# A change to a kernel

A Trainium2 kernel in raw Bass. Each change is traced through the code before it is run; then its result is given, and at the end why.

## The inputs

From the reference program:

~~~python
D_MODEL = 2048
BATCH = 1
SEQ = 256
DEPTH = 1
ATTN_WIDTH = D_MODEL // 2
HEAD_DIM_ATTN = 128
N_HEADS_ATTN = ATTN_WIDTH // HEAD_DIM_ATTN
DILATION_PATTERNS = ((128, 1), (512, 4), (2048, 16))
RET_WIDTH = D_MODEL // 2
N_HEADS_RET = 4
RET_V_DIM = RET_WIDTH // N_HEADS_RET
RET_QK_DIM = RET_V_DIM // 2
RET_CHUNK = 128
MIX_WIDTH = ATTN_WIDTH + RET_WIDTH
IN_SPLIT_SIZES = (ATTN_WIDTH, ATTN_WIDTH, ATTN_WIDTH, ATTN_WIDTH,
                  N_HEADS_RET * RET_QK_DIM, N_HEADS_RET * RET_QK_DIM, RET_WIDTH, RET_WIDTH)
IN_PROJ_WIDTH = sum(IN_SPLIT_SIZES)
IN_SPLIT_IDX = tuple(int(i) for i in np.cumsum(IN_SPLIT_SIZES)[:-1])
NORM_EPS = 1e-6
MASK_VALUE = -1e30
DEPTH_2 = 2
N_A = DEPTH_2 // 2
N_B = DEPTH_2 - N_A
A_QK_DIM = 128
A_V_DIM = 2 * A_QK_DIM
A_HEADS = D_MODEL // A_V_DIM
A_WIDTH = A_HEADS * A_V_DIM
B_HEAD_DIM = 128
B_HEADS = D_MODEL // B_HEAD_DIM
B_WIDTH = B_HEADS * B_HEAD_DIM
BLOCK = 128
NEG = -1e30
EPS = 1e-5
_drawn_inputs = setup_inputs
def setup_inputs(seed=0):
    out = dict(first_inputs(seed))
    for name, value in second_inputs(seed + 1).items():
        if name != "x":
            out[name + "_2"] = value
    return out
def setup_inputs(seed=0):
    import zlib
    import numpy as np
    out = dict(_drawn_inputs(seed))
    spreads = {}
    factors = {'norm_gain': 8.0,
     'b_ada': 3.62,
     'final_gain': 2.694,
     'b_mod_2': 5.839,
     'a_lam_k2_2': 8.0,
     'a_subln_g_2': 8.0,
     'kv_b_mod_2': 8.0}
    for name, (base, spread) in spreads.items():
        noise = np.random.default_rng([zlib.crc32(name.encode()), seed]).standard_normal(out[name].shape)
        drawn = base * np.exp(spread * noise) if base else spread * noise
        out[name] = __import__('jax').numpy.asarray(drawn.astype(out[name].dtype))
    for name, factor in factors.items():
        out[name] = (out[name] * factor).astype(out[name].dtype)
    return out
~~~

## The kernel

This version passes the check below. Parts that the changes do not touch are left out, as marked.

~~~python
import math
from contextlib import ExitStack
import numpy as np
import concourse.bass as bass
from concourse import mybir
F32 = mybir.dt.float32
F32R = mybir.dt.float32r
ALU = mybir.AluOpType
ACT = mybir.ActivationFunctionType
P = 128
D = 2048
SEQ = 256
TT = SEQ // P
KT = D // P
CHUNK = 512
STEP_KT = 2
STEPS = KT // STEP_KT
# ... lines 18 to 24 stand in the diff
RET_HEADS = 4
DIFF_HEADS = 8
FOX_HEADS = 16
HEAD = 128
# ... lines 29 to 45 left out
STEP_AT = [{h: s for s, h in enumerate(STEP_HALVES)}] + 2 * [{2 * s: s for s in range(1, 19)}]
# ... lines 47 to 95 left out
WEIGHT_CHUNKS = sum(n for _, _, n, _ in WEIGHT_RUNS)
# ... lines 97 to 106 left out
def gemv_steps(pair):
    n = PAIR_TILES.get(pair, 0)
    first = HEAD_TILES + sum(k for p, k in PAIR_TILES.items() if p < pair)
    if pair == 4:
        return [(h, first + i) for i, h in enumerate((0, 1, 3, 4, 6, 9, 10))]
    begin, end = {3: (0, 16), 5: (0, 15), 8: (1, 9), 18: (1, 9), 22: (0, 7), 9: (6, 16), 19: (5, 16)}.get(pair, (1, 14))
    return [(begin + i * ((end - begin) / n), first + i) for i in range(n)]
def evac_at(pair):
    return 4 * (pair - sum(p < pair for p in UNIT_PAIRS))
def units_before(pair):
    return UNITS_OF_PAIR * sum(p < pair for p in UNIT_PAIRS)
# ... lines 118 to 123 left out
def rounds_at(pair, h):
# ... lines 125 to 127 left out
    if pair in TURN_ENDS and h == TURN_END_AT:
        return [(TURN_ENDS[pair], r) for r in range(GATED_ROUNDS, TURNS)]
# ... lines 130 to 195 left out
def two_blocks(nc, a, out):
# ... lines 197 to 217 left out
    HEAD_ROOTS = {key: n for n, key in enumerate(k for k in ROOTS if k[0] == "head")}
    ROOTS = {key: n for n, key in enumerate(ROOTS)}
    with ExitStack() as ctx:
# ... lines 221 to 224 left out
        def sem(name):
            return ctx.enter_context(nc.semaphore(name))
        resid = sb("resid", [P, TT, D])
        act_parts = sb("act_parts", [P, KT, 2, SEQ], F32R)
        act_hi, act_lo = act_parts[:, :, 0], act_parts[:, :, 1]
        with nc.sbuf_tensor("late_hi", [P, COVER - LEAD, STEP_KT, CHUNK], F32R) as late_hi, \
                nc.sbuf_tensor("rest_of_q_and_k", [P, (2 * TT - 1) * D], F32), \
                nc.sbuf_tensor("early_hi", [P, LEAD, STEP_KT, CHUNK], F32R) as early_hi:
            pass
        area = sb("area", [P, 3, TT, D])
        Q, K, V = 0, 1, 2
        heads = area[:].rearrange("p w t (u n) -> p w (t u) n", n=SEQ)
        w_hi = sb("w_hi", [P, LEAD, STEP_KT, CHUNK], F32R)
        with nc.sbuf_tensor("raw", [P, SLOTS, STEP_KT, CHUNK], F32) as raw:
            pass
        w_lo = sb("w_lo", [P, SLOTS, STEP_KT, CHUNK], F32R)
        gw = sb("gw", [P, GEMV_RING, D])
        c_act = sb("c_act", [P, D])
# ... lines 243 to 275 left out
        side = sb("side", [P, 2, CHUNK])
        banks = [psum(f"bank{i}", [P, CHUNK]) for i in range(8)]
        acc_banks, t_bank, s_banks, o_bank = banks[0:4], banks[4], banks[5:7], banks[7]
        ident_landed = sem("ident_landed")
        vecs_landed = sem("vecs_landed")
        c_landed = [sem(f"c_landed{i}") for i in range(2)]
        decays_landed = sem("decays_landed")
        lambda_landed = sem("lambda_landed")
        forget_landed = sem("forget_landed")
        bias_first = sem("bias_first")
        x_landed = [sem(f"x_landed{tt}") for tt in range(TT)]
        raw_landed = [sem(f"raw_landed{i}") for i in range(SLOTS)]
        gw_landed = [sem(f"gw_landed{i}") for i in range(HEAD_RING)]
        rows_landed = sem("rows_landed")
        bias_landed = [sem(f"bias_landed{i}") for i in range(2)]
        stored = sem("stored")
        hi_ready = sem("hi_ready")
        lo_ready = sem("lo_ready")
        half_used = sem("half_used")
# ... lines 295 to 302 left out
        head_kept = sem("head_kept")
# ... lines 304 to 310 left out
        gemv_used = sem("gemv_used")
# ... lines 312 to 324 left out
        unit_kept = sem("unit_kept")
        dve_chain = sem("dve_chain")
        consts_ready = sem("consts_ready")
# ... lines 328 to 333 stand in the diff
        sigmoid_to_dve = sem("sigmoid_to_dve")
        lam_products = sem("lam_products")
        lam_exped = sem("lam_exped")
# ... lines 337 to 351 left out
        def spare(n):
            return probs[:, n % 3 * CHUNK:(n % 3 + 1) * CHUNK]
# ... lines 354 to 359 left out
            if isinstance(value, int) and value <= 0:
                return
            eng.wait_ge(s, value)
# ... lines 363 to 368 stand in the diff
            return decay_table(h + 1) if h + 1 < RET_HEADS else side[:, 1]
        def q_cols(layer, u):
            if is_ret(layer, u):
                return 1024 + (u - DIL_HEADS) * WIDE
            return u * HEAD
        def k_src(layer, u, tt):
            if is_ret(layer, u):
                c = q_cols(layer, u) + HEAD
                return area[:, Q, tt, c:c + HEAD]
            return area[:, K, tt, u * HEAD:(u + 1) * HEAD]
# ... lines 379 to 387 left out
            return probs[:, s * w:(s + 1) * w]
        def blocks(layer):
            return ((0, 256), (256, 512)) if layer == 0 else ((0, 128), (128, 384))
        def row_of(v):
            return v.rearrange("(a n) -> a n", a=1).broadcast_to([P, v.shape[0]])
        def row_slot(g):
            return g % HEAD_RING if g < 3 * HEAD_RING else g % GEMV_RING
        def row_before(g):
            return next((f for f in range(g - 1, -1, -1) if row_slot(f) == row_slot(g)), None)
        def gemv_slot(g):
            i = row_slot(g)
            if i < GEMV_RING:
                dst = gw[:, i].rearrange("p (t n) -> p t n", t=TT)
            else:
                dst = area[:, (K, V)[i - GEMV_RING], :, 1024:2048]
            return dst, gw_landed[i], 16 * sum(row_slot(f) == i for f in range(g + 1))
        def mod_at(g):
            return (g % 2, g // 2) if g < HEAD_TILES else (g // KT, g % KT)
        ret_qk = area[:, Q, :, 1024:2048].rearrange("p t (h c e) -> p t c h e", c=2, e=HEAD)
        def part(q, tt):
            if q in (6, 7):
                return area[:, K, tt, 1024 + (q - 6) * CHUNK:1024 + (q - 5) * CHUNK]
            which, col = (V, 1024 + (q - 8) * CHUNK) if q >= 8 else (q // 2, q % 2 * CHUNK)
            return area[:, which, tt, col:col + CHUNK]
        def part_scale(q):
            return QK_SCALE if q in (0, 1, 7) else 1.0
        def turn_bank(m, r):
            return banks[4 + r % TURN_BANKS]
        def row_places(layer):
            return area[:, K, 1], area[:, Q, 1]
        def y_place(layer):
            return V if layer else Q
# ... lines 420 to 432 left out
        MOD_SRC = ([(a["t_ada"], D * i) for i in range(3)] + [(a["t_mod0"], D * i) for i in range(3)]
                   + [(a["t_kv_mod"], D * i) for i in range(2)] + [(a["t_mod1"], D * i) for i in range(3)])
        DECAY_LOADS, DECAY_LOADS_AT, BIAS_LOADS_AT = 4, 60, 56
        gate_rows = nc.dram_tensor("gate_rows", (3, D), F32, kind="Internal").ap()
        forget_sums = nc.dram_tensor("forget_sums", (FOX_HEADS, 384), F32, kind="Internal").ap()
# ... lines 438 to 446 stand in the diff
                            (side[:, 0], a["t_fwd"]), (side[:, 1], a["t_bwd"]))[n]
                sp.dma_start(dst, src).then_inc(decays_landed, 16)
            def load_step(row, j):
                sp.dma_start(raw[:, j % SLOTS].rearrange("p k n -> p (k n)"), w_steps[bass.ds(row, P), :]
# ... lines 451 to 457 stand in the diff
                load_step(k * P, k)
                if k == DECAY_LOADS_AT:
                    sp.wait_ge(head_lo, KT)
                if 0 <= k - DECAY_LOADS_AT < DECAY_LOADS:
                    decay_load(k - DECAY_LOADS_AT)
                if 0 <= k - BIAS_LOADS_AT < 2:
                    i = k - BIAS_LOADS_AT
                    sp.dma_start(bias[:, i], a["t_dil"][i]).then_inc(bias_first, 16)
            with sp.Fori(0, WEIGHT_CHUNKS) as i:
                for j in range(STEPS):
                    k = FRONT_STEPS + j
                    sp.wait_ge(half_used, i * STEPS + (k - SLOTS + 1))
                    load_step(i * (STEPS * P) + k * P, j)
            for n in range(2 * TT):
                tt, cols = n // 2, slice(n % 2 * D // 2, (n % 2 + 1) * D // 2)
                sp.wait_ge(resid_ready, 2 * TT + n + 1)
                sp.dma_start(out[0, tt * P:(tt + 1) * P, cols], resid[:, tt, cols]).then_inc(stored, 16)
            sp.wait_ge(stored, 16 * 2 * TT)
        @block.gpsimd
        def _(pool):
            pool.memset(minus_half[:], -0.5).then_inc(consts_ready, 1)
            def load(g):
                dst, landed, _ = gemv_slot(g)
                if row_before(g) is not None:
                    pool.wait_ge(gemv_used, row_before(g) + 1)
                if g == 3 * KT + GEMV_RING - 1:
                    pool.wait_ge(gemv_used, 3 * KT)
                    pool.dma_start(c_act[:], row_of(a["c_2"][0])).then_inc(c_landed[1], 16)
                b, k = mod_at(g)
                src, row = MOD_SRC[b]
                pool.dma_start(dst, src[row + k * P:row + (k + 1) * P].rearrange("p (t n) -> p t n", t=TT)
                               ).then_inc(landed, 16)
                if b - 1 in GATES and k == GEMV_RING - 1:
# ... lines 491 to 495 left out
            def inverse_root(key):
# ... lines 497 to 503 left out
                elif key[0] == "x":
                    pool.wait_ge(consts_ready, 1)
                    pool.wait_ge(x_squared, TT)
                    nc.gpsimd.tensor_scalar(mean_sq[:], square_sums[:], 1.0 / D, NORM_EPS,
# ... lines 508 to 523 left out
            def loads_after(pair):
                steps = gemv_steps(pair)
                for h in range(PAIR_STEPS):
                    if steps_of(pair, h):
                        layer, s = steps_of(pair, h)
                        if root_at(layer, s) is not None:
                            inverse_root(("head", layer, root_at(layer, s)))
                    for i, (at, g) in enumerate(steps):
                        if h <= at < h + 1 and g + GEMV_RING < MODS * KT:
                            if pair in NORM_PAIR and i == max(len(steps) - GEMV_RING, 0):
                                inverse_root(("norm", NORM_PAIR.index(pair), 0))
                                pool.wait_ge(raw_landed[LEAD - 1], 16 * (2 * pair + 3))
                            load(g + GEMV_RING)
                    if steps_of(pair, h):
                        layer, s = steps_of(pair, h)
                        if layer == 2 and 2 <= s + 1 < UNITS[2]:
                            mask_row(s + 1)
                if pair == ATTENTION_PAIR[2] - 1:
                    mask_row(0)
                    mask_row(1)
            pool.wait_ge(x_landed[0], 16)
# ... lines 545 to 551 stand in the diff
                loads_after(p)
                if p == max(PAIR_TILES):
                    store_gate(2)
                if p in NORM_PAIR:
                    inverse_root(("norm", NORM_PAIR.index(p), 1))
                if p == PAIRS - 1:
                    for tt in range(TT):
                        inverse_root(("norm", 2, tt))
# ... lines 560 to 576 stand in the diff
                        held = in_bank_before(n, q, later)
                        if held and held[1]:
                            pe.wait_ge(evacuated, 2 * (CLOSED[1].index(held[0]) + 1))
# ... lines 580 to 582 left out
                for i, (q, kt) in enumerate(FRONT[n]):
# ... lines 584 to 588 left out
                    for tt in range(TT):
                        dst = banks[2 * bank_of(q, later) + tt][:]
                        hi = act_hi[:, kt, tt * P:(tt + 1) * P]
                        lo = act_lo[:, kt, tt * P:(tt + 1) * P]
                        nc.tensor.matmul(dst, hi, w_hi[:, n % LEAD, i], start=(kt == first), stop=False)
                        nc.tensor.matmul(dst, hi, w_lo[:, n % SLOTS, i], start=False, stop=False)
                        last = nc.tensor.matmul(dst, lo, w_hi[:, n % LEAD, i], start=False, stop=(kt == stop - 1))
                last.then_inc(half_used, 1)
            def turn_round(m, src, r):
                wait(pe, turned_lo, TURNS * (m - 1) + (r - TURN_BANKS + 1 if r >= TURN_BANKS else 0))
# ... lines 599 to 616 left out
            def unit_half(p, h):
# ... lines 618 to 625 left out
                for k in range(UNIT_KT):
                    kt = UNIT_KT * a + k
                    cols = slice(k * P, (k + 1) * P)
                    if kt == 0:
                        nc.tensor.matmul(bank[:], hi[:, cols], act_parts[:, kt].rearrange("p b t -> p (b t)"),
                                         start=True, stop=False)
                    last = nc.tensor.matmul(bank[:, 0:SEQ], lo[:, cols], act_hi[:, kt], start=False, stop=False)
                    if kt:
                        last = nc.tensor.matmul(bank[:], hi[:, cols], act_parts[:, kt].rearrange("p b t -> p (b t)"),
# ... lines 635 to 641 left out
            def tile_products(c, j, k, tt, w=None):
                kt = STEP_KT * j + k
                w = w_hi[:, j % LEAD] if w is None else w
                dst = acc_banks[2 * c + tt][:]
                hi = act_hi[:, kt, tt * P:(tt + 1) * P]
                lo = act_lo[:, kt, tt * P:(tt + 1) * P]
                nc.tensor.matmul(dst, hi, w[:, k], start=(kt == 0), stop=False)
                nc.tensor.matmul(dst, hi, w_lo[:, j % SLOTS, k], start=False, stop=False)
                return nc.tensor.matmul(dst, lo, w[:, k], start=False, stop=(kt == KT - 1))
# ... lines 651 to 686 left out
            def tile_round(m, i):
                tt, q = TILE_ROUNDS[i]
                wait(pe, turned_lo, TURNS * (m - 1) + (i - TURN_BANKS + 1 if i >= TURN_BANKS else 0))
                for k in range(4):
                    kt = 4 * q + k
                    last = nc.tensor.transpose(turn_bank(m, i)[:, k * P:(k + 1) * P],
                                               resid[:, tt, kt * P:(kt + 1) * P], ident[:])
                last.then_inc(turned, 1)
            def normed_pair(m, layer):
                p = TURN_PAIR[m]
                done = TURNS * (m - 1)
# ... lines 698 to 733 left out
                for h in range(COVER, PAIR_STEPS):
                    if h < STEPS:
                        pe.wait_ge(turned_hi, done + TURNS)
                        pe.wait_ge(turned_lo, done + TURNS)
                    half(p, h)
            def turn_rounds(p, h):
                for m, r in rounds_at(p, h):
                    layer = {1: 0, 3: 1, 6: 2}.get(m)
                    if layer is None:
# ... lines 743 to 745 left out
                        turn_round(m, resid, r)
# ... lines 747 to 751 left out
                    pe.wait_ge(gated, 8 * layer + TT * (2 * r * P // CHUNK + 1))
                    turn_round(m, area[:, y_place(layer)], r)
            def begun_pair(p):
                m = TURN_PAIR.index(p)
                for h in range(PAIR_STEPS):
                    if p in UNIT_PAIRS and h in (0, 2):
                        pe.wait_ge(turned_hi, TURNS * (m - 1) + (h + 2) * TURNS // 4)
                        pe.wait_ge(turned_lo, TURNS * (m - 1) + (h + 2) * TURNS // 4)
                    elif p not in UNIT_PAIRS and h < STEPS:
                        pe.wait_ge(turned_hi, TURNS * (m - 1) + h + 1)
                        pe.wait_ge(turned_lo, TURNS * (m - 1) + h + 1)
# ... lines 763 to 782 left out
            def scores_step(layer, s):
                units, u0 = UNITS[layer], UNIT0[layer]
                if layer == 0 and s < units:
# ... lines 786 to 789 left out
                    for tt in range(TT):
                        nc.tensor.transpose(t_bank[:, tt * P:(tt + 1) * P], area[:, Q, tt, c:c + HEAD], ident[:])
# ... lines 792 to 795 left out
                if 0 <= s - 1 < units:
# ... lines 797 to 800 left out
                    else:
                        pe.wait_ge(unit_kept, FIRST_Q_UNIT[layer] + u + 1)
                        q, k = heads[:, Q, u], heads[:, K, u]
# ... lines 804 to 809 left out
                    else:
                        for tt, (c0, c1) in enumerate(blocks(layer)):
# ... lines 812 to 814 left out
            def values_step(layer, s):
                units, u0, o0 = UNITS[layer], UNIT0[layer], OUT0[layer]
                if has_probs(layer, s - 2):
# ... lines 818 to 824 left out
                    for tt, (c0, c1) in enumerate(blocks(layer)):
# ... lines 826 to 830 left out
                if 0 <= s - 3 < units and out_of(layer, s - 3) is not None:
# ... lines 832 to 845 left out
                    for tt in range(TT):
                        keys = TT if layer == 0 else tt + 1
                        for j in range(keys):
                            at = j * SEQ + tt * P if layer == 0 else (tt if j == 0 else 2) * P
                            last = nc.tensor.matmul(o_bank[:, tt * w:(tt + 1) * w], pt[:, at:at + P],
                                                    area[:, V, j, c:c + w], start=(j == 0), stop=(j == keys - 1))
                    last.then_inc(weighed, 1)
            def forget_scores():
                pe.wait_ge(forget_split, 2)
                pe.wait_ge(t_free, T[("forget_rows",)])
                dst = t_bank[0:FOX_HEADS, 0:SEQ]
                for kt in range(KT):
                    nc.tensor.matmul(dst, wf_hi[:, kt], act_hi[:, kt], start=(kt == 0), stop=False)
                    nc.tensor.matmul(dst, wf_lo[:, kt], act_hi[:, kt], start=False, stop=False)
                    last = nc.tensor.matmul(dst, wf_hi[:, kt], act_lo[:, kt], start=False, stop=(kt == KT - 1))
                last.then_inc(t_ready, 1)
            def forget_turn():
                pe.wait_ge(forget_copied, 1)
                pe.wait_ge(t_free, T[("forget",)])
                for tt in range(TT):
                    last = nc.tensor.transpose(t_bank[:, tt * FOX_HEADS:(tt + 1) * FOX_HEADS],
                                               side[0:FOX_HEADS, 0, tt * P:(tt + 1) * P],
# ... lines 868 to 903 left out
            attention_pair(25)
            attention_pair(26)
            begun_pair(27)
# ... lines 907 to 913 stand in the diff
                act.wait_ge(raw_landed[j % SLOTS], landed)
                wait(act, half_used, half + (1 - LEAD))
                nc.scalar.copy(w_hi[:, b], raw[:, j % SLOTS]).then_inc(hi_ready, 1)
# ... lines 917 to 920 left out
            def decay_powers(n):
# ... lines 922 to 925 left out
                nc.scalar.activation(decay_table(n), side[:, 0], ACT.Exp, scale=decay[:, n:n + 1])
                nc.scalar.activation(decay_other(n), side[:, 1], ACT.Exp,
# ... lines 928 to 934 left out
            def silu_gate(layer):
                def copy_out(i, p0, c):
                    if p0 == GATE_PAIR[0]:
                        act.wait_ge(decay_used, RET_HEADS)
                    for tt in range(TT):
                        wait(act, gated, i * 4 + (8 * layer + 4 * (p0 - GATE_PAIR[layer]) + 2 * c + tt - 1))
                        nc.scalar.activation(side[:, tt], acc_banks[2 * c + tt][:], ACT.Silu).then_inc(evacuated, 1)
                return copy_out
            def split_early(p, h):
                act.wait_ge(raw_landed[h], 16 * (2 * p + 1))
                nc.scalar.copy(early_hi[:, h], raw[:, h]).then_inc(hi_ready, 1)
            def split_late(p, n):
                act.wait_ge(raw_landed[COVER + n], 16 * (2 * p + 2))
                nc.scalar.copy(late_hi[:, n], raw[:, COVER + n]).then_inc(hi_ready, 1)
            def square_chunk(n):
                act.wait_ge(summed, TT * (n + 1))
                for tt in range(TT):
                    wait(act, chunk_squared, TT * n + tt)
                    nc.scalar.activation(probs_t[:, 0], resid[:, tt, n * CHUNK:(n + 1) * CHUNK], ACT.Square,
                                         accum_out=chunk_squares[:, tt, n:n + 1]).then_inc(chunk_squared, 1)
            def tile_round(m, n, i, shift):
                tt, q = TILE_ROUNDS[i]
                layer = n - 1
                if i in BY_HALVES:
                    for n2 in range(2):
                        act.wait_ge(tile_shifted, 2 * (len(BY_HALVES) * layer + BY_HALVES.index(i)) + n2 + 1)
                        kt = 4 * q + 2 * n2
                        nc.scalar.copy(act_hi[:, kt:kt + 2, tt * P:(tt + 1) * P],
                                       side[:, tt, n2 * SEQ:(n2 + 1) * SEQ].rearrange("p (k t) -> p k t", k=2)
                                       ).then_inc(turned_hi if n2 else first_hi, 1)
                    return
                act.wait_ge(turned, TURNS * (m - 1) + i + 1)
                act_at = BY_ACT.index(i)
                if act_at >= 3:
                    act.wait_ge(turned_lo, TURNS * (m - 1) + BY_ACT[act_at - 3] + 1)
# ... lines 970 to 979 left out
            def turn_tiles(m, n, shift):
                act.wait_ge(scales_ready, n)
                def split(j):
                    k = PAIR_STEPS * TURN_PAIR[m] + j
                    act.wait_ge(raw_landed[j], 16 * (k // SLOTS + 1))
# ... lines 985 to 1000 left out
            def last_pair(p):
                for h in range(STEPS - LEAD):
                    chunk_halves(0, 2, 2 * p, [h + LEAD])
                for j in range(STEPS):
                    act.wait_ge(raw_landed[j], 16 * (2 * p + 2))
# ... lines 1006 to 1066 left out
            def plain_round(m, r):
                act.wait_ge(turned, TURNS * (m - 1) + r + 1)
                nc.scalar.copy(act_hi[:, 2 * r:2 * r + 2], banks[4 + r % TURN_BANKS][:].rearrange(
                    "p (k t) -> p k t", k=2)).then_inc(turned_hi, 1)
            def turn_round(m, n, r, shift):
                act.wait_ge(turned, TURNS * (m - 1) + r + 1)
# ... lines 1073 to 1078 left out
            def gate_rows_of(layer):
                act.wait_ge(weighed, OUT0[layer] + OUTS[layer])
                act.wait_ge(gate_stored, 16 * (layer + 1))
                act.dma_start(area[:, K, 0], row_of(gate_rows[layer])).then_inc(gate_landed, 16)
            def norm_rows(layer):
                gain, shift = row_places(layer)
                act.wait_ge(weighed, OUT0[layer] + OUTS[layer])
                act.dma_start(gain, row_of(a["final_gain"] if layer == 0 else a["ln_g_2"][layer - 1])
                              ).then_inc(rows_landed, 16)
                if layer:
                    act.dma_start(shift, row_of(a["ln_b_2"][layer - 1])).then_inc(rows_landed, 16)
# ... lines 1090 to 1096 left out
            def exp_step(layer, s):
                units, u0, o0 = UNITS[layer], UNIT0[layer], OUT0[layer]
                if 0 <= s - 1 < units and not is_ret(layer, s - 1):
# ... lines 1100 to 1106 left out
                    for tt, (c0, c1) in enumerate(blocks(layer)):
# ... lines 1108 to 1140 left out
            def load_row(u):
                act.wait_ge(forget_stored, 32)
                act.dma_start(forget_bias(u), row_of(forget_sums[u])).then_inc(row_landed[u % 2], 16)
            def sigmoid_exp(n, cols):
                act.wait_ge(sigmoid_to_act, 2 * n + 1)
                nc.scalar.activation(ls[:, 2, 0:cols], ls[:, 1, 0:cols], ACT.Exp).then_inc(sigmoid_to_dve, 1)
            def sigmoid_ln(n, cols):
                act.wait_ge(sigmoid_to_act, 2 * n + 2)
                nc.scalar.activation(ls[:, 4, 0:cols], ls[:, 3, 0:cols], ACT.Ln).then_inc(sigmoid_to_dve, 1)
            def lambda_loads():
                act.wait_ge(turned_lo, TURNS * 2)
                for n, name in enumerate(("a_lam_q1_2", "a_lam_q2_2", "a_lam_k1_2", "a_lam_k2_2")):
                    act.dma_start(probs[:, n * HEAD:(n + 1) * HEAD], row_of(a[name][0])).then_inc(lambda_landed, 16)
                act.dma_start(subln[:], row_of(a["a_subln_g_2"][0])).then_inc(lambda_landed, 16)
            def forget_loads():
                act.wait_ge(weighed, OUT0[1] + OUTS[1])
                act.dma_start(w_forget.rearrange("p k n -> p (k n)"), a["t_forget"]).then_inc(forget_landed, 16)
                act.dma_start(b_forget[:], row_of(a["kv_b_f_2"])).then_inc(forget_landed, 16)
                act.dma_start(neg_upto[:], a["t_neg_upto"]).then_inc(forget_landed, 16)
            def silu_of_c(n):
# ... lines 1161 to 1174 stand in the diff
                                     scale=scale, bias=shift).then_inc(head_hi, 1)
                wait(act, head_lo, kt - 1)
                nc.scalar.activation(side[:, kt % 2, 0:SEQ].rearrange("p (t n) -> p t n", t=TT), src, ACT.Identity,
                                     scale=scale, bias=shift).then_inc(head_shifted, 1)
            def head_step(n):
                split_high(n, n, 16 * (n // SLOTS + 1))
# ... lines 1181 to 1199 stand in the diff
            def front():
                for m in range(2, FRONT_STEPS + LEAD):
                    n = m - LEAD
# ... lines 1203 to 1208 left out
                    head_step(m)
# ... lines 1210 to 1212 left out
                    if at == C_AT:
                        silu_of_c(2)
# ... lines 1215 to 1219 left out
            def keep_at(which, first, scale=1.0, col=0):
                return keep(lambda i, p0, c, tt: area[:, which, tt, bass.ds(
                    i * (2 * CHUNK) + (col + (2 * (p0 - first) + c) * CHUNK), CHUNK)], scale)
# ... lines 1223 to 1231 left out
            pair(0, 9, keep_at(V, 9))
            pair(0, 10, keep_at(V, 9))
# ... lines 1234 to 1247 left out
            pair(0, 19, keep_at(V, 19))
            pair(0, 20, None)
            pair(0, 21, None)
            pair(0, 22, keep_at(V, 21))
# ... lines 1252 to 1262 left out
        def _(dve):
# ... lines 1264 to 1286 left out
            def gemv_step(g):
                b, k = mod_at(g)
                w, landed, count = gemv_slot(g)
                dve.wait_ge(silu_ready, 1 if b <= ADA_GATE else 2)
                dve.wait_ge(landed, count)
                nc.vector.tensor_tensor_reduce(out=w, in0=w, in1=c_act[:].rearrange("p (t n) -> p t n", t=TT),
                                               scale=1.0, scalar=0.0, op0=ALU.mult,
                                               op1=ALU.add, accum_out=products[:, b, k:k + 1]
                                               ).then_inc(gemv_used, 1)
            def head_finish(kt):
                dve.wait_ge(gemv_used, 2 * kt + 2)
# ... lines 1298 to 1305 left out
            def head_low(kt):
                dve.wait_ge(head_hi, kt + 1)
                dve.wait_ge(head_shifted, kt + 1)
# ... lines 1309 to 1315 stand in the diff
                dve.wait_ge(root_ready, 1)
                nc.vector.tensor_scalar(area[:, Q, 1], resid[:, 1], rstd[:, 1:2], None, ALU.mult
                                        ).then_inc(xhat_ready, 1)
# ... lines 1319 to 1328 left out
            def add_part(n):
                for q in closed_at(n, 1):
                    dve.wait_ge(half_used, n + 1)
                    dve.wait_ge(parted, 2 * (CLOSED[0].index(q) + 1))
                    for tt in range(TT):
                        dst, bank = part(q, tt), banks[2 * bank_of(q, 1) + tt][:]
                        first = part(q, tt)
                        if q in (6, 7):
                            dst = ret_qk[:, tt, q - 6]
                            first, bank = (a.rearrange("p (h e) -> p h e", e=HEAD) for a in (first, bank))
                        nc.vector.scalar_tensor_tensor(out=dst, in0=bank, scalar=part_scale(q), in1=first,
# ... lines 1340 to 1370 left out
            def finish_mod(b):
                dve.wait_ge(gemv_used, KT * (b + 1))
                nc.vector.tensor_tensor(mod[:, b], products[:, b], vecs[:, VEC_BIAS + KT * b:VEC_BIAS + KT * (b + 1)],
                                        ALU.add).then_inc(mod_ready, 1)
            def gate_y(layer):
                heads = ((4, 8, 10, 12), (2, 4, 6, 8), (4, 8, 12, 16))[layer]
                def take(i, p0, c):
                    p1 = p0 - GATE_PAIR[layer]
                    dve.wait_ge(finished, OUT0[layer] + heads[2 * p1 + c])
                    for tt in range(TT):
                        y = area[:, y_place(layer), tt, bass.ds(i * (2 * CHUNK) + (2 * p1 + c) * CHUNK, CHUNK)]
                        dve.wait_ge(evacuated, evac_at(p0) + 2 * c + tt + 1)
                        nc.vector.tensor_tensor(y, y, side[:, tt], ALU.mult).then_inc(gated, 1)
# ... lines 1384 to 1389 left out
            def chunk_cols(layer, p0, c):
                n = 2 * (p0 - OUT_PAIR[layer]) + c
                return slice(n * CHUNK, (n + 1) * CHUNK)
            def gate_chunk(layer, p0, c):
                dve.wait_ge(half_used, PAIR_STEPS * p0 + STEPS * (c + 1))
                dve.wait_ge(gate_landed, 16 * (layer + 1))
                for tt in range(TT):
                    nc.vector.tensor_tensor(side[:, tt], acc_banks[2 * c + tt][:],
                                            area[:, K, 0, chunk_cols(layer, p0, c)], ALU.mult).then_inc(evacuated, 1)
            def sum_chunk(layer, p0, c):
                n = 2 * (p0 - OUT_PAIR[layer]) + c
                cols = chunk_cols(layer, p0, c)
                for tt in range(TT):
                    x = resid[:, tt, cols]
                    dve.wait_ge(evacuated, evac_at(p0) + 2 * c + tt + 1)
                    nc.vector.scalar_tensor_tensor(out=x, in0=x, scalar=DN_ALPHA if layer else 1.0, in1=side[:, tt],
# ... lines 1406 to 1408 left out
                for tt in range(TT):
                    dve.wait_ge(summed, 8 * layer + 2 * n + tt + 1)
                    nc.vector.bn_stats(stats[:, tt, n], resid[:, tt, cols]).then_inc(measured, 1)
            def last_pair(p0):
                c = 1
                first_col = slice(D - 2 * CHUNK, D - CHUNK)
# ... lines 1415 to 1425 left out
                for tt in range(TT):
                    nc.vector.tensor_tensor(side[:, tt], acc_banks[tt][:], area[:, K, 0, first_col], ALU.mult
                                            ).then_inc(evacuated, 1)
                low(LEAD + 1)
                for tt in range(TT):
                    dve.wait_ge(evacuated, base + tt + 1)
                    nc.vector.scalar_tensor_tensor(out=resid[:, tt, first_col], in0=resid[:, tt, first_col],
                                                   scalar=DN_ALPHA, in1=side[:, tt], op0=ALU.mult, op1=ALU.add
                                                   ).then_inc(summed, 1)
                low(LEAD + 2)
                for tt in range(TT):
                    dve.wait_ge(summed, 8 * 2 + 4 + tt + 1)
                    nc.vector.bn_stats(stats[:, tt, 2], resid[:, tt, first_col]).then_inc(measured, 1)
                low(LEAD + 3)
                gain, shift = row_places(2)
                half_row = [slice(n * D // 2, (n + 1) * D // 2) for n in range(2)]
                cols = slice(D - CHUNK, D)
                for tt in range(TT):
# ... lines 1444 to 1447 left out
                    nc.vector.tensor_tensor(side[:, tt], acc_banks[2 * c + tt][:], area[:, K, 0, cols], ALU.mult
                                            ).then_inc(evacuated, 1)
                    dve.wait_ge(evacuated, evac_at(p0) + 2 * c + tt + 1)
                    nc.vector.scalar_tensor_tensor(out=resid[:, tt, cols], in0=resid[:, tt, cols], scalar=DN_ALPHA,
                                                   in1=side[:, tt], op0=ALU.mult, op1=ALU.add).then_inc(summed, 1)
                    dve.wait_ge(summed, 8 * 2 + 6 + tt + 1)
                    nc.vector.bn_stats(stats[:, tt, 3], resid[:, tt, cols]).then_inc(measured, 1)
# ... lines 1455 to 1459 left out
                    for x in half_row:
                        nc.vector.scalar_tensor_tensor(out=resid[:, tt, x], in0=resid[:, tt, x],
# ... lines 1462 to 1464 left out
                    for n, x in enumerate(half_row):
                        dve.wait_ge(normed, 4 * TT + 2 * tt + n + 1)
                        nc.vector.scalar_tensor_tensor(out=resid[:, tt, x], in0=resid[:, tt, x],
                                                       scalar=rstd[:, tt:tt + 1], in1=shift[:, x],
                                                       op0=ALU.mult, op1=ALU.add).then_inc(resid_ready, 1)
            def pair(p, take=None):
                gemv = gemv_steps(p)
                for h in range(PAIR_STEPS):
# ... lines 1473 to 1501 left out
                    if (p, h) == (FORGET_PAIR, FORGET_COPY):
                        dve.wait_ge(t_ready, T[("forget_rows",)] + 1)
                        for n, used in enumerate((forget_copied, t_free)):
                            cols = slice(n * P, (n + 1) * P)
                            nc.vector.tensor_copy(side[0:FOX_HEADS, 0, cols], t_bank[0:FOX_HEADS, cols]
# ... lines 1507 to 1524 left out
            def scale_turn(n, shift, scale):
# ... lines 1526 to 1533 left out
                if gain is None:
# ... lines 1535 to 1541 left out
            def turn_round(m, n, r, shift):
                dve.wait_ge(turned_hi, TURNS * (m - 1) + r + 1)
                for k in range(2):
                    kt = 2 * r + k
                    nc.vector.tensor_scalar(side[:, r % 2, k * SEQ:(k + 1) * SEQ],
# ... lines 1547 to 1550 left out
                nc.vector.tensor_tensor(act_lo[:, 2 * r:2 * r + 2], side[:, r % 2].rearrange("p (k t) -> p k t", k=2),
# ... lines 1552 to 1558 left out
            def plain_round(m, r):
                dve.wait_ge(turned_hi, TURNS * (m - 1) + r + 1)
                nc.vector.tensor_tensor(act_lo[:, 2 * r:2 * r + 2],
                                        banks[4 + r % TURN_BANKS][:].rearrange("p (k t) -> p k t", k=2),
                                        act_hi[:, 2 * r:2 * r + 2].bitcast(F32), ALU.subtract).then_inc(turned_lo, 1)
            def square_most():
# ... lines 1565 to 1567 left out
                link(nc.vector.tensor_scalar(most_squares[:], most_squares[:], 1.0 / D, NORM_EPS, ALU.mult, ALU.add))
            def norm_pair_end(layer, m, n, shift, scale):
                p0 = NORM_PAIR[layer]
                cols = slice(D - CHUNK, D)
                x = resid[:, :, cols]
                steps = PAIR_STEPS * (p0 + 1)
                turn_shift = kv_shift if layer else shift
                def gate_tile(tt):
# ... lines 1576 to 1579 left out
                    nc.vector.tensor_tensor(side[:, tt], acc_banks[2 + tt][:], area[:, K, 0, cols], ALU.mult
                                            ).then_inc(evacuated, 1)
                def sum_tile(tt):
                    dve.wait_ge(evacuated, evac_at(p0) + 2 + tt + 1)
                    nc.vector.scalar_tensor_tensor(out=x[:, tt], in0=x[:, tt], scalar=DN_ALPHA if layer else 1.0,
                                                   in1=side[:, tt], op0=ALU.mult, op1=ALU.add).then_inc(summed, 1)
# ... lines 1586 to 1594 left out
                def spread_tile(tt):
                    if layer == 0:
                        dve.wait_ge(measured, tt + 1)
                        nc.vector.scalar_tensor_tensor(out=mean_sq[:, tt:tt + 1], in0=chunk_squares[:, tt, 3:4],
                                                       scalar=1.0 / D, in1=most_squares[:, tt:tt + 1], op0=ALU.mult,
# ... lines 1600 to 1613 left out
                def shift_halves(i):
                    tt, q = TILE_ROUNDS[i]
                    dve.wait_ge(turned, TURNS * (m - 1) + i + 1)
# ... lines 1617 to 1624 left out
                def low_halves(i):
# ... lines 1626 to 1631 left out
                    dve.wait_ge(turned_hi, TURNS * (m - 1) + i + 1)
# ... lines 1633 to 1635 left out
                def low_round(i):
                    tt, q = TILE_ROUNDS[i]
                    dve.wait_ge(turned_hi, TURNS * (m - 1) + i + 1)
# ... lines 1639 to 1861 left out
        for i, (q, kt) in enumerate(units):
# ... lines 1863 to 1900 left out
~~~

## The check

Each version is built for the chip and then run in the instruction-level simulator with its race detector on. The run must end, and the outputs must be finite and agree with the reference within bounds. A version can fail by a data race, a semaphore race, a deadlock, NaN or inf, wrong values, a read of memory that it has not written, or a refusal by the build. The simulator fills memory that was never written with NaN and refuses most reads of bytes that still belong to an earlier tile. The race detector takes semaphore waits and drains, with what follows from them, as order. Queue order serves between TensorE's matmuls and transposes, except in the row-tile case below; on another engine it does not order a compute instruction's write after an earlier compute instruction's read, whatever the distance. It also counts as data races, when nothing orders them, two engines on one PSUM bank and 32-partition quadrant, reads included; two matmuls from different row tiles of one tiling mode into one bank and quadrant; and two Pool instructions in which different Q7 cores both read or both write the same 16 partitions, the cores being counted from each operand's start partition. A wait on an engine's compute instruction covers its earlier compute instructions. Most reads of SBUF or PSUM bytes last written under another tensor's name are refused, padding included.

## Change 1, to the kernel above

~~~diff
--- before.py
+++ after.py
@@ -18,7 +18,7 @@
 SLOTS = 8
 LEAD = 4
 GEMV_RING = 3
-HEAD_RING = 4
+HEAD_RING = 3
 TURN_BANKS = 4
 TURNS = KT // 2
 DIL_HEADS = 8
@@ -328,6 +328,8 @@
         forget_split = sem("forget_split")
         forget_copied = sem("forget_copied")
         silu_ready = sem("silu_ready")
+        ones_ready = sem("ones_ready")
+        c_spread = sem("c_spread")
         xhat_ready = sem("xhat_ready")
         scales_ready = sem("scales_ready")
         sigmoid_to_act = sem("sigmoid_to_act")
@@ -363,6 +365,7 @@
         def forget_bias(u):
             return bias[:].rearrange("p a n -> p (a n)")[:, u % 2 * 384:(u % 2 + 1) * 384]
         diagonal = bias[:, 1, CHUNK - P:CHUNK]
+        c_row, ones = area[0:1, V, 0], side[0:1, 0, 0:P]
         def decay_table(h):
             return area[:, K, h // 2, 1024 + (h % 2) * 512:1024 + (h % 2) * 512 + 512]
         def decay_other(h):
@@ -438,9 +441,12 @@
         block = ctx.enter_context(nc.Block())
         @block.sync
         def _(sp):
-            sp.dma_start(resid[:, 1], a["x"][0, P:2 * P]).then_inc(x_landed[1], 16)
-            sp.dma_start(c_act[:], row_of(a["c"][0])).then_inc(c_landed[0], 16)
+            sp.dma_start(c_row, a["c"]).then_inc(c_landed[0], 16)
+            for n in range(2):
+                cols = slice(n * D // 2, (n + 1) * D // 2)
+                sp.dma_start(resid[:, 1, cols], a["x"][0, P:2 * P, cols]).then_inc(x_landed[1], 16)
             sp.dma_start(vecs[:], a["t_vecs"]).then_inc(vecs_landed, 16)
+            sp.wait_ge(x_landed[1], 32)
             def decay_load(n):
                 dst, src = ((decay[:, 0:4], row_of(a["ret_decay_logit_f"][0])),
                             (decay[:, 4:8], row_of(a["ret_decay_logit_b"][0])),
@@ -451,7 +457,7 @@
                              ).then_inc(raw_landed[j % SLOTS], 16)
             for k in range(FRONT_STEPS):
                 if k == 2:
-                    sp.wait_ge(gw_landed[1], 16)
+                    sp.wait_ge(gw_landed[2], 16)
                 if k < LEAD_STEPS:
                     wait(sp, lo_ready, k - HEAD_LEAD + 1)
                 wait(sp, half_used, k - SLOTS + 1)
@@ -545,7 +551,7 @@
             load(0)
             load(1)
             inverse_root(("x",))
-            pool.wait_ge(raw_landed[1], 16)
+            pool.wait_ge(raw_landed[0], 16)
             for g in range(2, HEAD_TILES + GEMV_RING):
                 load(g)
             for p in range(FIRST_PAIR, PAIRS):
@@ -560,17 +566,25 @@
         @block.tensor
         def _(pe):
             def head():
+                pe.wait_ge(ones_ready, 1)
+                pe.wait_ge(c_landed[0], 16)
+                for n in range(4):
+                    nc.tensor.matmul(banks[4 + n][:], ones, c_row[:, n * CHUNK:(n + 1) * CHUNK], start=True, stop=True
+                                     ).then_inc(c_spread, 1)
                 pe.wait_ge(ident_landed, 16)
                 pe.wait_ge(xhat_ready, TT)
                 for r in range(TURNS):
+                    if r == 4:
+                        pe.wait_ge(silu_ready, 1)
                     for tt in range(TT):
                         for k in range(2):
                             kt = 2 * r + k
                             last = nc.tensor.transpose(banks[r][:, (2 * tt + k) * P:(2 * tt + k + 1) * P],
                                                        area[:, Q, tt, kt * P:(kt + 1) * P], ident[:])
                     last.then_inc(head_turned, 1)
-                pe.wait_ge(head_kept, TURNS)
             def front_step(n):
+                if n < 2:
+                    pe.wait_ge(head_kept, 4 * (n + 1))
                 for q, kt in FRONT[n]:
                     later = later_part(q, kt)
                     if kt == (PARTED[q] if later else 0):
@@ -907,7 +921,9 @@
             last_pair(PAIRS - 1)
         @block.scalar
         def _(act):
-            act.dma_start(resid[:, 0], a["x"][0, 0:P]).then_inc(x_landed[0], 16)
+            for n in range(2):
+                cols = slice(n * D // 2, (n + 1) * D // 2)
+                act.dma_start(resid[:, 0, cols], a["x"][0, 0:P, cols]).then_inc(x_landed[0], 16)
             act.dma_start(ident[:], a["t_ident"]).then_inc(ident_landed, 16)
             def split_high(half, j, landed):
                 b = j % LEAD
@@ -1161,14 +1177,21 @@
                 act.wait_ge(c_landed[n - 1], 16)
                 nc.scalar.activation(c_act[:], c_act[:], ACT.Silu).then_inc(silu_ready, 1)
             def head_x():
-                act.wait_ge(x_landed[0], 16)
+                def spread_silu(n):
+                    act.wait_ge(c_spread, n + 1)
+                    return nc.scalar.activation(c_act[:, n * CHUNK:(n + 1) * CHUNK], banks[4 + n][:], ACT.Silu)
+                spread_silu(0)
+                spread_silu(1)
+                act.wait_ge(x_landed[0], 32)
                 nc.scalar.activation(area[:, Q, 0], resid[:, 0], ACT.Square,
                                      accum_out=square_sums[:, 0:1]).then_inc(x_squared, 1)
-                silu_of_c(1)
+                spread_silu(2)
+                spread_silu(3).then_inc(silu_ready, 1)
                 act.wait_ge(root_ready, 1)
                 nc.scalar.activation(area[:, Q, 0], resid[:, 0], ACT.Copy, scale=rstd[:, 0:1]).then_inc(xhat_ready, 1)
             def head_kt(kt):
                 act.wait_ge(head_scaled, kt + 1)
+                act.wait_ge(head_kept, kt // 2 + 1)
                 src = area[:, Q, :, kt * P:(kt + 1) * P]
                 scale, shift = scales[:, 0, kt:kt + 1], mod[:, ADA_SHIFT, kt:kt + 1]
                 nc.scalar.activation(act_hi[:, kt].rearrange("p (t n) -> p t n", t=TT), src, ACT.Identity,
@@ -1181,19 +1204,20 @@
             act.wait_ge(consts_ready, 1)
             nc.scalar.activation(lam[:, 7:8], minus_half[:, 0:1], ACT.Silu)
             head_x()
-            head_step(0)
-            head_step(1)
-            for r in range(TURNS):
+            def head_keep(r):
                 act.wait_ge(head_turned, r + 1)
                 nc.scalar.copy(area[:, Q, :, 2 * r * P:2 * (r + 1) * P],
                                banks[r][:].rearrange("p (t n) -> p t n", t=TT)).then_inc(head_kept, 1)
-            act.wait_ge(head_kept, TURNS)
+            head_step(0)
+            for r in range(6):
+                head_keep(r)
             head_kt(0)
+            for r in range(6, TURNS):
+                head_keep(r)
+            head_step(1)
             def keep_part(n):
                 for q in closed_at(n, 0):
                     act.wait_ge(half_used, n + 1)
-                    if q == 6:
-                        act.wait_ge(gemv_used, 3 * HEAD_RING)
                     for tt in range(TT):
                         nc.scalar.activation(part(q, tt), banks[2 * bank_of(q, 0) + tt][:], ACT.Copy,
                                              scale=part_scale(q)).then_inc(parted, 1)
@@ -1309,7 +1333,8 @@
                 nc.vector.tensor_tensor(act_lo[:, kt], side[:, kt % 2, 0:SEQ], act_hi[:, kt].bitcast(F32),
                                         ALU.subtract).then_inc(head_lo, 1)
             def head():
-                dve.wait_ge(x_landed[1], 16)
+                nc.vector.memset(ones, 1.0).then_inc(ones_ready, 1)
+                dve.wait_ge(x_landed[1], 32)
                 nc.vector.tensor_tensor_reduce(out=area[:, Q, 1], in0=resid[:, 1], in1=resid[:, 1], scale=1.0,
                                                scalar=0.0, op0=ALU.mult, op1=ALU.add,
                                                accum_out=square_sums[:, 1:2]).then_inc(x_squared, 1)
~~~

### Trace

1. The hunks in order.
   - `HEAD_RING` goes 4 to 3: the gemv ring slots, and the length of `gw_landed`.
   - New semaphores `ones_ready` and `c_spread`.
   - New views `c_row = area[0:1, V, 0]` and `ones = side[0:1, 0, 0:P]`.
   - SP: `c` goes to `c_row`; `resid[:, 1]` arrives in two DMAs on `x_landed[1]`, followed by a wait for 32.
   - SP at `k == 2` waits on `gw_landed[2]` instead of `gw_landed[1]`.
   - Pool waits on `raw_landed[0]` instead of `raw_landed[1]`.
   - PE: four matmuls into banks 4 to 7, a wait on `silu_ready` at r = 4, and `head_kept` waits inside `front_step`.
   - ACT: `resid[:, 0]` arrives in two DMAs on `x_landed[0]`. SiLU reads PSUM, `head_kt` waits on `head_kept`, the keeps are reordered around `head_kt(0)` and `head_step(1)`, and a `gemv_used` wait is dropped for q = 6.
   - DVE: memset of `ones`, and the wait on `x_landed[1]` becomes 32.

2. Ring of 3. `row_slot(g)` is g % 3 for g < 9 and g % 3 afterwards. For g = 0, 1, 2 there is no earlier row. For g = 3, `row_before` is 0, so the wait is `gemv_used` 1. For g = 34 it is 31, so the wait is 32. The count for g = 3 is 16 * 2 = 32 on `gw_landed[0]`. The branch to `area[:, (K, V)[...]` is never taken. The removed wait, `gemv_used, 3 * HEAD_RING` before part 6, protected `area[:, K, tt, 1024:1536]` from the old fourth slot. Nothing lands there now, so that removal closes.

3. `c_row`. Shapes: `area[0:1, V, 0]` is [1, 2048], and `a["c"]` has BATCH = 1 and D_MODEL = 2048. The writer is the SP DMA and the reader is PE after `pe.wait_ge(c_landed[0], 16)`, one DMA on that semaphore. Both use the name `area`. Could a later writer of V row 0 overtake the PE read? ACT executes `act.wait_ge(c_spread, n + 1)` up to 4 before any `keep_part`, so the reads are finished. Closed.

4. `ones`. The DVE memset increments `ones_ready` and PE waits for it. The stationary operand is [1, 128], the moving operand is [1, 512] and the output is [128, 512] fp32, which is one bank. All are legal, with 1 contraction row. ACT rewrites `side[:, 0, 0:SEQ]` in `head_kt(0)`, after `c_spread` reached 4 on the same engine. That wait covers the matmul reads and, through them, the memset. Closed.

5. Banks 4 to 7. The matmuls write them with `start=True`. ACT reads bank 4 + n after `c_spread` n + 1. The transposes write banks 0 to 3 at r = 0 to 3, then at r = 4 `pe.wait_ge(silu_ready, 1)` follows all four SiLU reads. Is there a PE write beside an ACT read of one bank? For r < 4 the banks differ. For r ≥ 4 the wait closes it. Each `c_act` chunk is written before `silu_ready` 1, and a wait on the last covers the earlier ones, so `gemv_step` reads whole data. The `c_2` DMA into `c_act` still waits for `gemv_used` 48.

6. `head_kept`. Round r writes Q columns 256r to 256r + 255 after `head_turned` r + 1, so the PE reads of them are over. `head_kt(0)` waits for `head_kept` 1, which matches round 0. kt = 7 waits for 4 and kt = 15 for 8. On PE, step 0 waits for 4 kept and step 1 for 8. By the `head_kept` wait alone, step 0 is safe only if `FRONT[0]` stays in banks 0 to 3. `FRONT` and `bank_of` are left out, so this cannot be settled.

7. Cycles. PE needs `ones_ready` (first on DVE's head) and `c_landed[0]` (first on SP). ACT squares x after `c_spread` 2 and its own x load. Pool's `inverse_root(("x",))` needs `x_squared` 2 and then gives `root_ready`. SP at k = 2 needs `gw_landed[2]`, whose load needs `raw_landed[0]`, issued at k = 0. `load(2)` has no row before it. There is no cycle. `head_kt(0)` now precedes `head_step(1)` and needs `head_scaled` 1. If DVE splits step 1 before finishing kt 0, this would lock, but the DVE head order (lines 1319 to 1328) is left out.

8. `raw_landed[0] >= 16` on Pool. The second increment of that semaphore comes at k = 8, after `half_used` 1, which needs step 0's split, which needs `raw_landed[0]` 16. So only the first load can satisfy the wait. `gw_landed[2] >= 16` works the same way: load 5 needs `gemv_used` 3, which needs `gw_landed[2]` 16. Both close.

9. `x_landed`. For `x_landed[1]`, two DMAs in flight give 32 in total. SP waits for 32 and DVE waits for 32. The full total has only one meaning. Closed.

10. `x_landed[0]`. ACT issues two DMAs back to back, for n = 0 and n = 1, each with `.then_inc(x_landed[0], 16)` and no wait between them. `head_x` on ACT waits for 32. Is there another waiter? Yes: the unchanged line before `load(0)` on Pool is `pool.wait_ge(x_landed[0], 16)`. Formerly one DMA made exactly 16. Now 16 can be reached by the n = 0 half, by the n = 1 half, or by a mix. The Trainium skill's DMA page states that two DMAs of one queue are not ordered, that completion is not FIFO per issuing engine, and that with two in flight on one semaphore a wait on a partial count can pass before the first has landed. So this wait can be met by different increments.

11. Does anything rely on the data behind that wait? Pool then issues `load(0)` and `load(1)` into `gw`, and the root reads `square_sums` after `x_squared` 2. Nothing on Pool reads `resid` on the strength of the 16, so there is no data race and no wrong value. The wait only paces the queue. By the check's wording, though, a semaphore race is a fault in itself, and nothing orders the second increment after the Pool wait. Among the printed waits there is no partial-count wait on DMAs in flight together: `stored` is awaited at its total, and the raw and gw counts are chained through their consumers.

12. Weighing. The buffers and banks close in steps 2 to 5, mainly through `c_spread` and `silu_ready`. The open items, bank use in `FRONT[0]` and DVE order at the head, rest on unprinted lines. The certain finding is the Pool wait for 16 on a semaphore that two unordered 16-increments now feed. It stands on every schedule and sits at the very start of the kernel. The remaining doubt is whether a wait used only for pacing is reported. The forecast is a semaphore race on `x_landed[0]`.

Verdict before the run: it fails with a semaphore race (chance of passing: 27 in 100).

### Result

The version failed with a semaphore race.

~~~text
SemaphoreRace: Pool (I-339) waits for semaphore $108 x_landed0 >= 16, which can be met by Activation (I-8614) (incremented it to 16) and also by Activation (I-8615) (incremented it to 32): on hardware the wait may pass after either.
~~~

## Why change 1 failed

Another version passed the same check. Against the failing version (the hunks that bear on the fault; 3 others are left out):

~~~diff
--- before.py
+++ after.py
@@ -283,9 +282,10 @@
         lambda_landed = sem("lambda_landed")
         forget_landed = sem("forget_landed")
         bias_first = sem("bias_first")
+        x_begun = sem("x_begun")
         x_landed = [sem(f"x_landed{tt}") for tt in range(TT)]
         raw_landed = [sem(f"raw_landed{i}") for i in range(SLOTS)]
-        gw_landed = [sem(f"gw_landed{i}") for i in range(HEAD_RING)]
+        gw_landed = [sem(f"gw_landed{i}") for i in range(GEMV_RING)]
         rows_landed = sem("rows_landed")
         bias_landed = [sem(f"bias_landed{i}") for i in range(2)]
         stored = sem("stored")
@@ -547,7 +541,7 @@
                 if pair == ATTENTION_PAIR[2] - 1:
                     mask_row(0)
                     mask_row(1)
-            pool.wait_ge(x_landed[0], 16)
+            pool.wait_ge(x_begun, 16)
             load(0)
             load(1)
             inverse_root(("x",))
@@ -921,9 +915,9 @@
             last_pair(PAIRS - 1)
         @block.scalar
         def _(act):
-            for n in range(2):
+            for n, landed in enumerate((x_begun, x_landed[0])):
                 cols = slice(n * D // 2, (n + 1) * D // 2)
-                act.dma_start(resid[:, 0, cols], a["x"][0, 0:P, cols]).then_inc(x_landed[0], 16)
+                act.dma_start(resid[:, 0, cols], a["x"][0, 0:P, cols]).then_inc(landed, 16)
             act.dma_start(ident[:], a["t_ident"]).then_inc(ident_landed, 16)
             def split_high(half, j, landed):
                 b = j % LEAD
@@ -1182,7 +1176,8 @@
                     return nc.scalar.activation(c_act[:, n * CHUNK:(n + 1) * CHUNK], banks[4 + n][:], ACT.Silu)
                 spread_silu(0)
                 spread_silu(1)
-                act.wait_ge(x_landed[0], 32)
+                act.wait_ge(x_begun, 16)
+                act.wait_ge(x_landed[0], 16)
                 nc.scalar.activation(area[:, Q, 0], resid[:, 0], ACT.Square,
                                      accum_out=square_sums[:, 0:1]).then_inc(x_squared, 1)
                 spread_silu(2)
~~~

The unchanged Pool line `pool.wait_ge(x_landed[0], 16)` had one possible source in the passing kernel: a single `act.dma_start(resid[:, 0], ...)` that added 16. Change 1 replaced it with a loop of two DMAs, each with `.then_inc(x_landed[0], 16)` and no wait between them. The total became 32. ACT's own wait was raised to 32, but Pool's stayed at 16. Either DMA can supply the first 16. The message names exactly this: Activation (I-8614) to 16, Activation (I-8615) to 32, "on hardware the wait may pass after either".

The deciding rule is the check's, shown by the message. The Trainium skill's DMA page supplies the mechanism: DMAs of one queue need not complete in order, and two in flight on one semaphore can fill a partial count together.

The repair's `x_begun`, the `enumerate((x_begun, x_landed[0]))` loop and Pool's wait on `x_begun` leave one increment per semaphore. ACT then waits for both before it reads `resid[:, 0]`. That cures the ambiguity. The ring clean-up has no part in it.

On a chip no harm follows by the printed code (not run). After the wait Pool issues `load(0)` and `load(1)` into unused `gw` slots, and its root waits separately for `x_squared`. The ACT read waits for the full 32. The wait only paces the loads.

The trace in hindsight. The forecast was right. Step 10 decided it, by finding Pool's leftover wait for 16 on a semaphore that two unordered DMAs now feed. Step 11 correctly separated that from any data hazard. One sentence of step 11 is false as worded: "Among the printed waits there is no partial-count wait on DMAs in flight together". The Pool wait under discussion is printed and is such a wait, so the sentence can hold only for the other waits. The recount agrees: row 34 waits for 32, the second `c` load waits for 48, and kt 7 and 15 wait for 4 and 8. Step 12's doubt whether a pacing-only wait is reported is settled: it is. Step 6 left bank use in `FRONT[0]` open and step 7 left the DVE order open. The failing run settles neither. The printed hunks of the passing version touch neither arrangement, and it passed, but three of its hunks are left out, so this is support and not proof.

To carry over. When one DMA is split into several that increment the same semaphore, find every wait on that semaphore on every engine, pacing waits included: a wait left at the old count can be met by any of the parts, unless each increment it does not count is ordered after the wait or after the increments it counts.
